# A change to a kernel

A Trainium2 kernel in Tile. Each change is traced through the code before it is run; then its result is given, and at the end why.

## The inputs

From the reference program:

~~~python
D_MODEL = 1024
BATCH = 1
SEQ = 256
DEPTH = 2
DA_HEADS = 4
DA_HEAD_DIM = 64
DA_WIDTH = DA_HEADS * 2 * DA_HEAD_DIM
MLA_HEADS = 4
MLA_Q_RANK = 256
MLA_KV_RANK = 128
MLA_NOPE_DIM = 64
MLA_ROPE_DIM = 32
MLA_V_DIM = 128
ROPE_THETA = 10000.0
AB_IN_WIDTH = 3 * DA_WIDTH + MLA_Q_RANK + MLA_KV_RANK + MLA_ROPE_DIM
AB_MIX_WIDTH = DA_WIDTH + MLA_HEADS * MLA_V_DIM
DIL_HEADS = 16
DIL_HEAD_DIM = 64
DIL_PATTERNS = ((128, 1), (512, 4), (2048, 16))
DIL_Q_BLOCK = 64
Q_BLOCK = 128
MOE_GROUPS = 4
MOE_EXPERTS_PER_GROUP = 8
MOE_EXPERTS = MOE_GROUPS * MOE_EXPERTS_PER_GROUP
MOE_TOP_K = 2
MOE_HIDDEN = 512
MOE_BLOCK = 256
N_EVEN = (DEPTH + 1) // 2
N_ODD = DEPTH // 2
DEEPNORM_ALPHA = (2 * DEPTH) ** 0.25
DEEPNORM_BETA = (8 * DEPTH) ** -0.25
NORM_EPS = 1e-5
kernel_name = 'hybrid_diff_mla_dilated_hmoe_encoder'
_drawn_inputs = setup_inputs
def setup_inputs(seed: int = 0) -> dict:
    key = jax.random.key(seed)
    ks = iter(jax.random.split(key, 32))
    def nrm(shape, scale):
        return jax.random.normal(next(ks), shape, jnp.float32) * scale
    def gain(shape):
        return 1.0 + nrm(shape, 0.02)
    d = D_MODEL
    dil_w = DIL_HEADS * DIL_HEAD_DIM
    return {
        'x': nrm((BATCH, SEQ, d), 1.0),
        'w_in_ab': nrm((N_EVEN, d, AB_IN_WIDTH), d ** -0.5),
        'lam_q1': nrm((N_EVEN, DA_HEAD_DIM), 0.1),
        'lam_k1': nrm((N_EVEN, DA_HEAD_DIM), 0.1),
        'lam_q2': nrm((N_EVEN, DA_HEAD_DIM), 0.1),
        'lam_k2': nrm((N_EVEN, DA_HEAD_DIM), 0.1),
        'diff_norm_g': gain((N_EVEN, 2 * DA_HEAD_DIM)),
        'mla_q_norm_g': gain((N_EVEN, MLA_Q_RANK)),
        'w_uq': nrm((N_EVEN, MLA_Q_RANK, MLA_HEADS * (MLA_NOPE_DIM + MLA_ROPE_DIM)), MLA_Q_RANK ** -0.5),
        'mla_kv_norm_g': gain((N_EVEN, MLA_KV_RANK)),
        'w_ukv': nrm((N_EVEN, MLA_KV_RANK, MLA_HEADS * (MLA_NOPE_DIM + MLA_V_DIM)), MLA_KV_RANK ** -0.5),
        'w_out_ab': nrm((N_EVEN, AB_MIX_WIDTH, d), AB_MIX_WIDTH ** -0.5 * DEEPNORM_BETA),
        'w_in_c': nrm((N_ODD, d, 3 * dil_w), d ** -0.5),
        'w_out_c': nrm((N_ODD, dil_w, d), dil_w ** -0.5 * DEEPNORM_BETA),
        'ln_mix_g': gain((DEPTH, d)),
        'ln_mix_b': nrm((DEPTH, d), 0.02),
        'moe_w_group': nrm((DEPTH, d, MOE_GROUPS), d ** -0.5),
        'moe_b_group': nrm((DEPTH, MOE_GROUPS), 0.01),
        'moe_w_route': nrm((DEPTH, d, MOE_EXPERTS), d ** -0.5),
        'moe_b_route': nrm((DEPTH, MOE_EXPERTS), 0.01),
        'moe_w_gate': nrm((DEPTH, MOE_EXPERTS, d, MOE_HIDDEN), d ** -0.5),
        'moe_w_up': nrm((DEPTH, MOE_EXPERTS, d, MOE_HIDDEN), d ** -0.5),
        'moe_w_down': nrm((DEPTH, MOE_EXPERTS, MOE_HIDDEN, d), MOE_HIDDEN ** -0.5 * DEEPNORM_BETA),
        'ln_ffn_g': gain((DEPTH, d)),
        'ln_ffn_b': nrm((DEPTH, d), 0.02),
    }
def setup_inputs(seed=0):
    import zlib
    import numpy as np
    out = dict(_drawn_inputs(seed))
    spreads = {}
    factors = {'lam_k2': 4.88,
     'diff_norm_g': 24.793,
     'mla_q_norm_g': 8.0,
     'mla_kv_norm_g': 8.0,
     'moe_b_group': 30.519,
     'moe_b_route': 15.868}
    for name, (base, spread) in spreads.items():
        noise = np.random.default_rng([zlib.crc32(name.encode()), seed]).standard_normal(out[name].shape)
        drawn = base * np.exp(spread * noise) if base else spread * noise
        out[name] = __import__('jax').numpy.asarray(drawn.astype(out[name].dtype))
    for name, factor in factors.items():
        out[name] = (out[name] * factor).astype(out[name].dtype)
    return out
~~~

## The kernel

This version passes the check below. Parts that the changes do not touch are left out, as marked.

~~~python
import math
from contextlib import ExitStack
import concourse.bass as bass
import concourse.tile as tile
from concourse import mybir
from concourse._compat import with_exitstack
F32 = mybir.dt.float32
F32R = mybir.dt.float32r
BF16 = mybir.dt.bfloat16
I32 = mybir.dt.int32
AF = mybir.ActivationFunctionType
OP = mybir.AluOpType
AX = mybir.AxisListType
PSUM = bass.MemoryType.PSUM
D = 1024
T = 256
KK = D // 128
HID = 512
GROUPS = 4
PER_GROUP = 8
EXPERTS = GROUPS * PER_GROUP
CAP = 64
SMALL = 32
FIXED = 4
HEAVY = 4
SORTED = EXPERTS - FIXED
BLOCKS = [(2, i) for i in range(0, FIXED + HEAVY, 2)]
BLOCKS += [(4, i) for i in range(FIXED + HEAVY, EXPERTS, 4)]
MAX_EXTRA = (2 * T) // (SMALL + 1)
ALPHA = (2 * 2) ** 0.25
EPS = 1e-5
LAM_INIT = 0.8 - 0.6 * math.exp(-0.3 * 0)
NEG = -1.0e30
RING = 16
PT_BUFS = 3
E_BUFS = 5
WH_BUFS = 3
LOOP_AFTER = len(BLOCKS) - 2
PIECE = 2048
AHEAD = 99
CLOCK = 60
EARLY = 5, 7
WO_ORDER = (0, 4, 1, 5, 2, 6, 3, 7), tuple(range(8))
CLOCK_START = 32
CLOCK_NEXT = 60
CLOCK_LAST = 18
DA_SLOPES = [(2.0 ** (-8.0 / 4)) ** (i + 1) for i in range(4)]
DIL_SLOPES = [(2.0 ** (-8.0 / 16)) ** (i + 1) for i in range(16)]
DA_SCALE = 64.0 ** -0.5
MLA_SCALE = 96.0 ** -0.5
DIL_SCALE = 64.0 ** -0.5
C_ID, C_COS, C_IOTA, C_D32, C_LT8, C_END = 0, 128, 384, 448, 480, 544
@with_exitstack
def trunk(ctx, tc, xT_d, x_d, wab_d, wla_d, wuq_d, wukv_d, woab_d, wc_d, wocd, wr_d, rb_d, gate_d, up_d, down_d,
          pv_d, lnrow_d, lam_d, const_d, tri_d, strip_d, out_d):
    nc = tc.nc
    cst = ctx.enter_context(tc.tile_pool(name="cst", bufs=1))
    ring = ctx.enter_context(tc.tile_pool(name="ring", bufs=RING))
    keep = ctx.enter_context(tc.tile_pool(name="keep", bufs=1))
    small = ctx.enter_context(tc.tile_pool(name="small", bufs=2))
    ps = ctx.enter_context(tc.tile_pool(name="ps", bufs=8, space=PSUM))
    def bank(name):
        return ps.tile([128, 512], F32, tag="bank", name=name)
    def piece(src, name):
        t = ring.tile([128, PIECE], F32, tag="w", name=name)
        nc.sync.dma_start(t, src)
        return t
    def piece_parts(parts, name):
        t = ring.tile([128, PIECE], F32, tag="w", name=name)
        for o, src in parts:
            nc.sync.dma_start(t[:, o:o + src.shape[-1]], src)
        return t
    def copy(i, out, in_):
        if i % 2:
            nc.scalar.activation(out, in_, AF.Copy)
        else:
            nc.vector.tensor_copy(out, in_)
    eps = cst.tile([128, 1], F32, name="eps")
    nc.vector.memset(eps, EPS)
    ones_b = cst.tile([128, 128], BF16, name="ones_b")
    nc.vector.memset(ones_b, 1.0)
    ones_f = cst.tile([128, 128], F32, name="ones_f")
    nc.vector.memset(ones_f, 1.0)
    nc.scalar.preload_act_table_set("natural_log_exp_and_others")
    def keep_clock(b, n):
        for i in range(n):
            nc.tensor.matmul(b[:, 0:128], lhsT=ones_b, rhs=ones_b, start=True, stop=True)
    keep_clock(bank("clk0"), CLOCK_START)
    xT = ring.tile([128, KK, T], F32, tag="w", name="xT0")
    la_w = [ring.tile([128, PIECE], F32, tag="w", name=f"wla{j}") for j in range(2)]
    for a, n in ((0, 1), (1, 1), (2, 2), (4, 2), (6, 2)):
        nc.sync.dma_start(xT[:, a:a + n], xT_d[:, a:a + n])
        o = a % 4 * 448
        nc.sync.dma_start(la_w[a // 4][:, o:o + n * 448], wla_d[:, a * 448:(a + n) * 448])
    pv = cst.tile([128, pv_d.shape[1]], F32, name="pv")
    nc.sync.dma_start(pv, pv_d)
    con = cst.tile([128, C_END], F32, name="con")
    tri = small.tile([128, 128], F32, name="tri_f", bufs=1)
    rb = cst.tile([128, 2, 36], F32, name="rb")
    wr = cst.tile([128, 2, KK, 36], F32, name="wr")
    xn_res = keep.tile([128, 2, D], F32, tag="x", name="x0")
    def load_late():
        nc.sync.dma_start(tri, tri_d)
        nc.sync.dma_start(rb, rb_d.partition_broadcast(128))
        nc.sync.dma_start(wr, wr_d)
        for c in range(2):
            nc.sync.dma_start(xn_res[:, c], x_d[c])
# ... lines 108 to 112 left out
    tri_b = cst.tile([128, 128], BF16, name="tri_b")
    def rstd_of(out, mean_sq, n):
        nc.scalar.activation(out, mean_sq, AF.Ln, bias=eps)
        nc.scalar.activation(out, out, AF.Exp, scale=-0.5)
    marks = {}
    def bias_strip(b, which):
        with ExitStack() as order:
            if "made" in marks:
                order.enter_context(tc.issue_after(marks["made"].ins))
            marks["strip"] = nc.gpsimd.dma_start(b, strip_d[which])
        return b
    def softmax_rows(pool, score, strip, scale, name):
        e = pool.tile([128, 2, T], F32, tag="e", name="e" + name, bufs=E_BUFS)
        st = pool.tile([128, 4], F32, tag="st", name="st" + name, bufs=8)
        if strip is not None:
            t = e
            for c in range(2):
                o = 128 - 128 * c
                nc.vector.tensor_tensor_reduce(t[:, c], score[:, c * T:(c + 1) * T], strip[:, o:o + T], 1.0, 0.0,
                                               OP.add, OP.max, st[:, c:c + 1])
        else:
            t = score.rearrange("p (c k) -> p c k", c=2)
            nc.vector.tensor_reduce(st[:, 0:2], t, axis=AX.X, op=OP.max)
        nc.vector.tensor_scalar(st[:, 0:2], st[:, 0:2], -scale, None, op0=OP.mult)
        for c in range(2):
            marks["exp"] = nc.scalar.activation(e[:, c], t[:, c], AF.Exp, bias=st[:, c:c + 1], scale=scale,
                                                accum_out=st[:, 2 + c:3 + c])
        return e, st
    def transposed(pool, p, name, i):
        pt = bank("pt" + name)
        ptv = pt.rearrange("p (k q) -> p k q", k=2)
        for c in range(2):
            for k in range(2):
                nc.tensor.transpose(ptv[:, k, c * 128:(c + 1) * 128], p[:, c, k * 128:(k + 1) * 128], ident)
        s = pool.tile([128, 2, T], F32, tag="pT", name="pT" + name, bufs=PT_BUFS)
        copy(i, s, ptv)
        return s
    def split_into(parts, src, low=nc.vector):
        high = nc.scalar.activation(parts[0], src, AF.Copy)
        marks["split"] = high, low.tensor_tensor(parts[1], src, parts[0].bitcast(F32), op=OP.subtract)
    def split(pool, src, name):
        parts = [pool.tile([128] + list(src.shape[1:]), F32R, tag=t, name=name + t, bufs=WH_BUFS) for t in ("wh", "wl")]
        split_into(parts, src)
        return parts
    def mm3(out, lhs, rhs, first, last):
        nc.tensor.matmul(out, lhsT=lhs[0], rhs=rhs[0], start=first, stop=False)
        nc.tensor.matmul(out, lhsT=lhs[0], rhs=rhs[1], start=False, stop=False)
        nc.tensor.matmul(out, lhsT=lhs[1], rhs=rhs[0], start=False, stop=last)
    class Jobs:
        def __init__(self):
            self.todo, self.made = [], []
        def put(self, prep, run):
            self.todo.append((prep, run))
        def next(self):
            while len(self.made) < 2 and self.todo:
                prep, run = self.todo.pop(0)
                self.made.append((prep(), run))
            made, run = self.made.pop(0)
            run(made)
    class OutProj:
        def __init__(self, pool, o, w_tiles, order):
            self.pool, self.o, self.w, self.order = pool, o, w_tiles, order
            self.acc, self.done = None, [[0, 0], [0, 0]]
        def prep(self, kk):
            i = self.order.index(kk)
            v = self.w[i // 2][:, i % 2 * 1024:i % 2 * 1024 + 1024]
            return [split(self.pool, v[:, h * 512:(h + 1) * 512], f"wo{kk}{h}") for h in range(2)]
        def prep_piece(self, j):
            parts = [ring.tile([128, PIECE], F32R, tag="w", name=f"wo{j}{n}") for n in "hl"]
            with tc.issue_after(marks["exp"].ins):
                for i in range(4):
                    split_into([p[:, i * 512:(i + 1) * 512] for p in parts], self.w[j][:, i * 512:(i + 1) * 512],
                               nc.gpsimd)
            return {self.order[2 * j + k]: [[p[:, (2 * k + h) * 512:(2 * k + h + 1) * 512] for p in parts] for h in range(2)]
                    for k in range(2)}
        def run(self, kk, w, cs=(0, 1), hs=(0, 1)):
            if self.acc is None:
                self.acc = [[bank(f"mix{c}{h}") for h in range(2)] for c in range(2)]
            for c in cs:
                sl = slice(c * 128, (c + 1) * 128)
                for h in hs:
                    n = self.done[c][h]
                    mm3(self.acc[c][h], [p[:, kk, sl] for p in self.o], w[h], n == 0, n == KK - 1)
                    self.done[c][h] += 1
        def keep_last(self, kks, ws):
            self.last = [(kk, ws[kk]) for kk in kks]
            return self
        def finish(self, c, h):
            for kk, w in self.last:
                self.run(kk, w, (c,), (h,))
            return self.acc[c][h]
    def load_rows(which):
        gb = keep.tile([128, 2, D], F32, tag="gb", name=f"gb{which}")
        for j in range(2):
            nc.gpsimd.dma_start(gb[:, j], lnrow_d[which, j:j + 1, :].partition_broadcast(128))
        return gb
    def moments(stt, c, which):
        mv = small.tile([128, 4], F32, tag="mv", name=f"mv{which}{c}")
        nc.vector.bn_aggr(mv[:, 0:2], stt)
        nc.vector.tensor_scalar(mv[:, 3:4], mv[:, 0:1], -1.0, None, op0=OP.mult)
        rstd_of(mv[:, 2:3], mv[:, 1:2], 1)
        nc.scalar.activation(mv[:, 3:4], mv[:, 3:4], AF.Copy, scale=mv[:, 2:3])
        return mv
    def stats(c, which):
        return small.tile([128, 2, 6], F32, tag="bn", name=f"bn{which}{c}")
    def carried(r, name):
        accs = {}
        for h in range(2):
            for c in range(2):
                accs[c, h] = bank(f"fin{name}{c}{h}")
                nc.tensor.matmul(accs[c, h], lhsT=ident, rhs=r[:, c, h * 512:(h + 1) * 512], start=True, stop=False)
        return accs
    def moments_of(accs, which):
        stt = [stats(c, which) for c in range(2)]
        mv = small.tile([128, 4, 2], F32, tag="mv2", name=f"mv2{which}")
        for h in range(2):
            for c in range(2):
                nc.vector.bn_stats(stt[c][:, h], accs[c, h])
        for c in range(2):
            nc.vector.bn_aggr(mv[:, 0:2, c], stt[c])
        rstd_of(mv[:, 2], mv[:, 1], 1)
        nc.vector.scalar_tensor_tensor(mv[:, 3], mv[:, 0], -1.0, mv[:, 2], op0=OP.mult, op1=OP.mult)
        return [[mv[:, i, c:c + 1] for i in range(4)] for c in range(2)]
    def centred(out, acc, mv):
        nc.scalar.activation(out, acc, AF.Identity, bias=mv[3], scale=mv[2])
    def scaled(out, r, mv):
        for h in range(2):
            sl = slice(h * 512, (h + 1) * 512)
            nc.vector.tensor_scalar(out[:, sl], r[:, sl], mv[:, 0:1], mv[:, 2:3], op0=OP.subtract, op1=OP.mult)
    def gcol(which, kk):
        g0 = 8 + 16 * which + kk
        return pv[:, g0:g0 + 1], pv[:, g0 + 8:g0 + 9]
    def affine_col(i, out, src, which, kk):
        g, bb = gcol(which, kk)
        if i % 2:
            nc.scalar.activation(out, src, AF.Identity, bias=bb, scale=g)
        else:
            nc.vector.tensor_scalar(out, src, g, bb, op0=OP.mult, op1=OP.add)
    def columns(out, r, c, k4, which):
        b = bank(f"tr{which}{c}{k4}")
        for k in range(4):
            kk = 4 * k4 + k
            nc.tensor.transpose(b[:, k * 128:(k + 1) * 128], r[:, c, kk * 128:(kk + 1) * 128], ident)
        nc.scalar.activation(out, b.rearrange("p (k t) -> p k t", k=4), AF.Copy)
    def affine_rows(x, gb):
        made = [nc.gpsimd.tensor_tensor(x[:, c], x[:, c], gb[:, j], op=op)
                for c in range(2) for j, op in enumerate((OP.mult, OP.add))]
        return made[0], made[2]
    def behind(later, earlier):
        tc.add_manual_dep(later.ins, earlier.ins.name,
                          mybir.DependencyInfo(mybir.DependencyClass.Sync, mybir.DependencyReason.DATA), reason="behind")
    wrb = cst.tile([128, KK, 36], F32, name="wrb")
    wsum = cst.tile([128, 72], F32, name="wsum")
    def prepare_router(layer, after):
        g0 = 8 + 32 * layer
        g, bb = [pv[:, o:o + KK][:, :, None].to_broadcast([128, KK, 36]) for o in (g0, g0 + 8)]
        with tc.issue_after(marks["strip"].ins):
            nc.gpsimd.tensor_tensor(wrb, wr[:, layer], bb, op=OP.mult)
            nc.gpsimd.tensor_tensor(wr[:, layer], wr[:, layer], g, op=OP.mult)
        with tc.issue_after(after.ins):
            if layer == 0:
                nc.vector.tensor_copy(tri_b, tri)
# ... lines 275 to 280 left out
    def mixer_norm(pool, op, x_in, r, layer):
        which = 2 * layer
        clk = bank(f"clk{layer}")
        keep_clock(clk, 1)
        lg_ps = []
        rT = [pool.tile([128, KK, 128], F32, tag=f"y{c}", name=f"rT{layer}{c}", bufs=1) for c in range(2)]
        stt = [stats(c, which) for c in range(2)]
        mvs = []
        def residual(c, h):
            sl = slice(h * 512, (h + 1) * 512)
            nc.vector.scalar_tensor_tensor(r[:, c, sl], x_in[:, c, sl], ALPHA, op.finish(c, h),
                                           op0=OP.mult, op1=OP.add)
            marks["res"] = nc.vector.bn_stats(stt[c][:, h], r[:, c, sl])
        def turned(c, k4):
            columns(rT[c][:, 4 * k4:4 * k4 + 4], r, c, k4, which)
        def logits(c, k4):
            if k4 == 0:
                lg_ps.append(bank(f"lg{layer}{c}"))
            for kk in range(4 * k4, 4 * k4 + 4):
                last = nc.tensor.matmul(lg_ps[c][:, 0:36], lhsT=rT[c][:, kk], rhs=wr[:, layer, kk],
                                        start=kk == 0, stop=kk == KK - 1)
            return last
        residual(0, 0)
        residual(0, 1)
        mvs.append(moments(stt[0], 0, which))
        turned(0, 0)
        turned(0, 1)
# ... lines 308 to 312 left out
        logits(0, 1)
        mvs.append(moments(stt[1], 1, which))
        logits(1, 0)
        return lg_ps, mvs, logits(1, 1), clk
    def halves(r, mvs, xh, xl):
        for c in range(2):
            if c == 0:
                scaled(r[:, c], r[:, c], mvs[c])
            for h in range(2):
                sl = slice(h * 512, (h + 1) * 512)
                if c:
                    with tc.issue_after(high.ins):
                        centred(r[:, c, sl], r[:, c, sl], [mvs[c][:, i:i + 1] for i in range(4)])
                high = nc.scalar.activation(xh[:, c, sl], r[:, c, sl], AF.Copy)
                low = nc.gpsimd.tensor_tensor(xl[:, c, sl], r[:, c, sl], xh[:, c, sl].bitcast(F32), op=OP.subtract)
        return low
    def route(pool, lg_ps, mvs, layer):
        v = nc.vector
        def t(shape, name, dt=F32):
            return pool.tile([128] + shape, dt, tag="rt_" + name, name=f"{name}{layer}", bufs=1)
        lg, gsel, f8, r8 = t([2, 36], "lg"), t([2, 4], "gsel"), t([2, 8], "f8"), t([2, 8], "r8")
        key, cmax, gd = t([2, 32], "key"), t([2], "cmax"), t([2], "gd")
        M = t([2, 32], "M", BF16)
        rk = [bank(f"rk{layer}{c}") for c in range(2)]
        def groups(a):
            return a.rearrange("p (g e) -> p g e", g=4)
        def spread(a):
            return a[:, None, :].to_broadcast([128, 4, 8])
        def chosen(c):
            return gsel[:, c, :, None].to_broadcast([128, 4, 8])
        for c in range(2):
            mv = mvs[c]
            with tc.issue_after(marks["f8" if c else "res"].ins):
                v.scalar_tensor_tensor(lg[:, c], wsum[:, 36:72], mv[:, 0:1], lg_ps[c][:, 0:36],
                                       op0=OP.mult, op1=OP.add)
# ... lines 348 to 354 left out
            v.tensor_tensor(fs, groups(lg[:, c, 4:36]), chosen(c), op=OP.mult)
            marks["f8"] = v.tensor_reduce(f8[:, c], fs.rearrange("p g e -> p e g"), axis=AX.X, op=OP.add)
            sh = [128, 8, 8]
            x = t([8, 2, 8], "x8")
# ... lines 359 to 396 left out
        def ordered(W):
# ... lines 398 to 401 left out
            big = pool.tile([128, n, n], F32, tag="y0", name=f"big{layer}", bufs=1)
# ... lines 403 to 405 left out
            one = pool.tile([128, n, n], F32, tag="y1", name=f"one{layer}", bufs=1)
# ... lines 407 to 429 left out
            n_i = t([1], "n_i", I32)
            marks["ordered"] = v.tensor_copy(n_i, n_f)
            return ids, out, extra, lite, n_i
        return key, weights_of, ordered
    def select(pool, keys, ne, cap, name, step=2):
        sel = pool.tile([128, 2, ne, cap], F32R, tag="sel", name="sel" + name)
        for c in range(0, 2, step):
            sh = [128, step, ne, cap]
            marks["sel"] = nc.vector.tensor_tensor(sel[:, c:c + step], iota[:, None, None, 0:cap].to_broadcast(sh),
                                    keys[:, c:c + step, :, None].to_broadcast(sh), op=OP.is_equal)
        return sel.rearrange("p c e s -> p c (e s)")
    def slot_side(pool, sel, ws, ne, cap, name):
        n = ne * cap
        b = bank("slot" + name)
        for c in range(2):
            nc.tensor.matmul(b[0:n, 0:ne], lhsT=sel[:, c].bitcast(F32), rhs=ws[:, c], start=c == 0, stop=c == 1)
        for c in range(2):
            nc.tensor.transpose(b[0:n, 128 * (c + 1):128 * (c + 2)], sel[:, c].bitcast(F32), ident)
        wcol = pool.tile([128, 1], F32, tag="wcol", name="wcol" + name)
        for s in range(ne):
            nc.vector.tensor_copy(wcol[cap * s:cap * s + cap], b[cap * s:cap * s + cap, s:s + 1])
        selT = pool.tile([128, 256], F32R, tag="selT", name="selT" + name)
        nc.scalar.activation(selT[0:n], b[0:n, 128:384], AF.Copy)
        return wcol, selT, b
    def gather(xg, parts, which, sel, n, name, k2s=range(KK // 2)):
        for k2 in k2s:
            b = bank("xg" + name)
            for k in range(2):
                kk = 2 * k2 + k
                for c in range(2):
                    for j in range(2):
                        nc.tensor.matmul(b[:, k * n:(k + 1) * n], lhsT=parts[j][:, c, kk * 128:(kk + 1) * 128],
                                         rhs=sel[:, c], start=c + j == 0, stop=c + j == 2)
            for k in range(2):
                kk = 2 * k2 + k
                affine_col(k2 % 2, xg[:, kk], b[:, k * n:(k + 1) * n], which, kk)
    def hidden(pool, g_ps, u_ps, n, name):
        h = pool.tile([128, HID], F32, tag="h", name="h" + name, bufs=1)
        marks["silu"] = nc.scalar.activation(h[0:n], g_ps[0:n], AF.Silu)
        nc.vector.tensor_tensor(h[0:n], h[0:n], u_ps[0:n], op=OP.mult)
        hT = pool.tile([128, 4, 128], F32, tag="hT", name="hT" + name)
        b = bank("hT" + name)
        bv = b.rearrange("p (k s) -> p k s", k=4)
        for k in range(4):
            turn = nc.tensor.transpose(bv[:, k, 0:n], h[0:n, k * 128:(k + 1) * 128], ident[0:n, 0:n])
        nc.vector.tensor_copy(hT[:, :, 0:n], bv[:, :, 0:n])
        return hT, turn
    def combine(pool, y_ps, side, n, r, name, first=False, accs=None):
        wcol, selT, _ = side
        yh = pool.tile([128, 2, 512], F32R, tag="y0", name="yh" + name, bufs=1)
        yl = pool.tile([128, 2, 512], F32R, tag="y1", name="yl" + name, bufs=1)
        for h in range(2):
            last = nc.scalar.activation(yh[0:n, h], y_ps[h][0:n], AF.Copy, scale=wcol[0:n])
            nc.vector.scalar_tensor_tensor(yl[0:n, h], y_ps[h][0:n], wcol[0:n], yh[0:n, h].bitcast(F32),
                                           op0=OP.mult, op1=OP.subtract)
# ... lines 485 to 499 left out
    moe_w = [{}, {}]
    def load_block(ws, layer, p, upto=99, ids=None):
        w = ws.setdefault(p, {})
        ne, first = BLOCKS[p]
        which = ws.setdefault(("at", p), {})
        for i in range(len(w), min(upto, 6 * ne)):
# ... lines 506 to 515 left out
            else:
                w[j, e, o] = piece(src, name)
    def expert_block(pool, layer, p, ws, xg, side, r, fetch):
        name = f"_{layer}_{p}"
        ne = BLOCKS[p][0]
# ... lines 521 to 547 left out
    def extra_block(pool, layer, parts, key, W, extra, lite, r):
        name = f"_x{layer}"
        v = nc.vector
        oh = pool.tile([128, 32], F32, tag="x_oh", name="x_oh")
        v.tensor_scalar(oh, extra, 0.0, None, op0=OP.is_gt)
        v.tensor_tensor(oh, oh, desc32, op=OP.mult)
        dm = pool.tile([128, 2], F32, tag="x_dm", name="x_dm")
        v.tensor_reduce(dm[:, 0:1], oh, axis=AX.X, op=OP.max)
        v.tensor_scalar(oh, oh, dm[:, 0:1], None, op0=OP.is_equal)
        eid = pool.tile([128, 1], I32, tag="x_eid", name="x_eid")
        v.tensor_scalar(eid, dm[:, 0:1], -1.0, float(EXPERTS), op0=OP.mult, op1=OP.add)
        ohb = oh[:, None, :].to_broadcast([128, 2, 32])
        pr = pool.tile([128, 2, 2, 32], F32, tag="x_pr", name="x_pr")
        v.tensor_tensor(pr[:, 0], key, ohb, op=OP.mult)
        v.tensor_tensor(pr[:, 1], W, ohb, op=OP.mult)
        col = pool.tile([128, 2, 2, 1], F32, tag="x_col", name="x_col")
        v.tensor_reduce(col, pr, axis=AX.X, op=OP.add)
        rem = pool.tile([128, 32], F32, tag="x_rem", name="x_rem")
# ... lines 566 to 575 left out
        xg = pool.tile([128, KK, CAP], F32, tag="x_xg", name="x_xg", bufs=1)
        gather(xg, parts, 2 * layer, sel, CAP, name)
        def piece(src, q):
            w = pool.tile([128, 1024], F32, tag=f"y{q % 2}", name="x_w", bufs=1)
            nc.gpsimd.dma_start(w, src[layer, bass.ds(e, 1), :, q * 1024:(q + 1) * 1024].rearrange("o p n -> (o p) n"))
            return w
# ... lines 582 to 597 left out
    def moe(layer, acc, x_in, xn, after):
        with tc.tile_pool(name=f"moe{layer}", bufs=2) as pool:
            xh = pool.tile([128, 2, D], F32R, name=f"xh{layer}", bufs=1)
            xl = keep.tile([128, 2, D], F32R, tag="xT", name=f"xl{layer}")
            if xn is None:
                xn = keep.tile([128, 2, D], F32, tag="r", name=f"r{layer}")
            lg_ps, mvs, last_lg, clk = mixer_norm(pool, acc, x_in, xn, layer)
            parts = (xh, xl)
            key, weights_of, ordered = route(pool, lg_ps, mvs, layer)
            low = halves(xn, mvs, xh, xl)
            gb = load_rows(2 * layer)
            r = xn
            ws = moe_w[layer]
            load_block(ws, layer, 0)
            W = ids = None
            for q in range(len(BLOCKS) // 2):
                name = f"_{layer}_q{q}"
                ne, first = BLOCKS[2 * q]
                cap = 128 // ne
                if first < FIXED:
                    keys = key[:, :, first:first + 2 * ne]
                else:
                    keys = keyS[:, :, first - FIXED:first - FIXED + 2 * ne]
                sel = select(pool, keys, 2 * ne, cap, name, 1 if q == 0 else 2)
                xg = keep.tile([128, KK, 4 * CAP], F32, tag=("x", "gb")[q % 2], name="xg" + name)
                def fetch(k2s):
                    gather(xg, parts, 2 * layer, sel, 4 * CAP, name, k2s)
                fetch(range(2 if q == 0 else 4))
                if q == 0:
                    with tc.issue_after(marks["sel"].ins):
                        W = weights_of()
                        ids, (keyS, WS), extra, lite, n_i = ordered(W)
                    with tc.issue_after(low.ins):
                        for first in affine_rows(r, gb):
                            behind(first, marks["ordered"])
                for p in (2 * q, 2 * q + 1):
                    if p + 1 < len(BLOCKS):
                        load_block(ws, layer, p + 1, AHEAD if p == LOOP_AFTER else 99, ids)
                    o = 128 * (p % 2)
                    at = BLOCKS[p][1]
                    def side():
                        w = W[:, :, at:at + ne] if at < FIXED else WS[:, :, at - FIXED:at - FIXED + ne]
                        return slot_side(pool, sel[:, :, o:o + 128], w, ne, cap, f"_{layer}_{p}")
                    last, accs = expert_block(pool, layer, p, ws.pop(p), xg, side, r, fetch)
                    if p == LOOP_AFTER:
                        n = nc.values_load(n_i[0:1, 0:1], min_val=0, max_val=MAX_EXTRA)
                        with tc.If(n > 0):
                            with tc.For_i(0, n):
                                extra_block(pool, layer, parts, key, W, extra, lite, r)
                        load_block(ws, layer, p + 1, 99, ids)
                if q == 0:
                    with tc.issue_after(last_lg.ins):
                        keep_clock(clk, CLOCK)
            nxt = after()
            with tc.issue_after(marks["silu"].ins):
                nc.scalar.preload_act_table_set("natural_log_exp_and_others")
        return nxt, r, accs
    def out_columns(name):
        t = [ring.tile([128, PIECE], F32R, tag="w", name=f"{name}{j}").rearrange("p (k t) -> p k t", k=KK)
             for j in range(2)]
        def put(kk, src):
            nc.scalar.activation(t[0][:, kk], src, AF.Copy)
            return nc.vector.tensor_tensor(t[1][:, kk], src, t[0][:, kk].bitcast(F32), op=OP.subtract)
        return t, put
    def qk_job(pool, jobs, x, w, keep_, key, j, scale, name, made=None):
        v = made or w.rearrange("p (k n) -> p k n", k=KK)[:, :, 128 * j:128 * j + 128]
        def prep():
            if made:
                return [[p[:, 8 * j + 4 * i:8 * j + 4 * i + 4] for p in made] for i in range(2)]
            return [split(pool, v[:, 4 * i:4 * i + 4], f"{name}h{i}") for i in range(2)]
        def run(ws):
            if j == 0:
                keep_[key] = pool.tile([128, 2, T], F32, tag="qk", name=name, bufs=2)
            b = bank(name)
            for kk in range(KK):
                mm3(b[:, 0:T], [p[:, kk % 4] for p in ws[kk // 4]], [p[:, kk] for p in x], kk == 0, kk == KK - 1)
            if j:
                with tc.issue_after(marks["hold"][-1].ins):
                    nc.vector.tensor_copy(keep_[key][:, 1], b[:, 0:T])
            else:
                nc.scalar.activation(keep_[key][:, 0], b[:, 0:T], AF.Copy, scale=scale)
        jobs.put(prep, run)
    def v_job(pool, jobs, x, w, i, out, banks, name):
        v = w.rearrange("p (k n) -> p k n", k=4)
        def prep():
            with ExitStack() as order:
                for m in marks.get("hold", ()) if i < 2 else ():
                    order.enter_context(tc.issue_after(m.ins))
                return [split(pool, v[:, k], f"{name}h{i}{k}") for k in range(2 * (i % 2), 2 * (i % 2) + 2)]
        def run(ws):
            if i == 0:
                banks.extend(bank(f"{name}{c}") for c in range(2))
            for c in range(2):
                for k in range(2):
                    kk = 2 * i + k
                    mm3(banks[c], [p[:, kk, c * 128:(c + 1) * 128] for p in x], ws[k], kk == 0, kk == KK - 1)
            if i == 3:
                for c in range(2):
                    copy(c, out[:, c], banks[c])
        jobs.put(prep, run)
    def heads_ab(pool, xT):
        lam = cst.tile([128, 2], F32, name="lam")
        lamv = pool.tile([128, 256], F32, tag="e", name="lamv", bufs=E_BUFS)
        nlam = cst.tile([128, 1], F32, name="nlam")
        dg = pool.tile([128, 1], F32, name="dg")
        nc.vector.tensor_scalar(dg, pv[:, 0:1], 1.0 - LAM_INIT, None, op0=OP.mult)
        o_parts, put_out = out_columns("oT")
        vab = keep.tile([128, 2, 2, 512], F32, tag="gb", name="vab")
        qkm = keep.tile([128, 2, 4, T], F32, tag="r", name="qkm")
        xh = ring.tile([128, KK, T], F32R, tag="w", name="xh0")
        xl = keep.tile([128, KK, T], F32R, tag="xT", name="xl0")
        x = (xh, xl)
        cqkv = [bank(f"cqkv{j}") for j in range(4)]
        for k2 in range(4):
            if k2:
                ks = slice(2 * k2, 2 * k2 + 2)
                split_into((xh[:, ks], xl[:, ks]), xT[:, ks])
            w = la_w[k2 // 2][:, k2 % 2 * 896:k2 % 2 * 896 + 896].rearrange("p (k n) -> p k n", k=2)
            for k in range(2):
                kk = 2 * k2 + k
                with ExitStack() as order:
                    if k2 == 0:
                        split_into((xh[:, kk], xl[:, kk]), xT[:, kk])
                        for m in marks["split"]:
                            order.enter_context(tc.issue_after(m.ins))
                    lp = split(pool, w[:, k], f"wlah{kk}")
                xr = [p[:, kk] for p in x]
# ... lines 725 to 731 left out
        mla = ring.tile([128, PIECE], F32, tag="w", name="mla")
# ... lines 733 to 735 left out
        def qk_jobs(h):
            w = qk_w[0] if h == 0 else piece(wab_d[h], f"wqk{h}")
            for j in range(2):
                qk_job(pool, jobs, x, w, qks, h, j, DA_SCALE, f"qk{h}{j}")
# ... lines 740 to 745 left out
        load_late()
        wo = [piece(woab_d[j], f"wo{j}") for j in range(4)]
        def diff_scores(h):
            qk = qks[h]
# ... lines 750 to 755 left out
            o = 1280 + 384 * (h % 2)
            strip = bias_strip(mla[:, o:o + 384], h)
            e1, st1 = softmax_rows(pool, sc[0], strip, 1.0, f"a{h}")
            e2, st2 = softmax_rows(pool, sc[1], strip, 1.0, f"b{h}")
            nc.vector.reciprocal(st1[:, 2:4], st1[:, 2:4])
            nc.vector.reciprocal(st2[:, 2:4], st2[:, 2:4])
# ... lines 762 to 767 left out
        def apply(pT, va, h, name):
            b = bank(name)
            for k in range(2):
                nc.tensor.matmul(b[:, 0:T], lhsT=va[:, k, h * 128:(h + 1) * 128], rhs=pT[:, k],
                                 start=k == 0, stop=k == 1)
            return b
        pts, pvs, rss = {}, {}, {}
        def diff_pv(va, h):
            pvs[h] = apply(pts[h], va, h, f"o{h}")
            sq = pool.tile([128, T], F32, tag="sq", name=f"osq{h}", bufs=2)
            nc.scalar.activation(sq, pvs[h][:, 0:T], AF.Square, scale=128.0 ** -0.5)
            rss[h] = sq
        def diff_norm(h):
            b = bank(f"oms{h}")
            nc.tensor.matmul(b[:, 0:T], lhsT=ones_f, rhs=rss[h], start=True, stop=True)
            rs = pool.tile([128, T], F32, tag="rs", name=f"ors{h}", bufs=2)
            rstd_of(rs, b[:, 0:T], T)
            nc.vector.scalar_tensor_tensor(rs, pvs[h][:, 0:T], dg, rs, op0=OP.mult, op1=OP.mult)
            return put_out(h, rs)
# ... lines 787 to 789 left out
        QM, KM = qkm[:, 0], qkm[:, 1]
        def rope(out, b, name):
            tm = ropes
            nc.vector.tensor_tensor(tm[64:96, 0], b[64:96, 0:T], cosin[64:96], op=OP.mult)
            nc.vector.tensor_tensor(tm[64:96, 1], b[96:128, 0:T], cosin[96:128], op=OP.mult)
            nc.vector.tensor_tensor(out, tm[64:96, 0], tm[64:96, 1], op=OP.add)
        def rms_cols(srcs, out, gains, name):
            b = bank(name)
            for j, s in enumerate(srcs):
                sq = pool.tile([128, T], F32, tag="sq", name=f"{name}sq{j}", bufs=2)
                nc.scalar.activation(sq, s[:, 0:T], AF.Square, scale=(128.0 * len(srcs)) ** -0.5)
                nc.tensor.matmul(b[:, 0:T], lhsT=ones_f, rhs=sq, start=j == 0, stop=j == len(srcs) - 1)
            rs = pool.tile([128, T], F32, tag="rs", name=name + "rs", bufs=2)
            rstd_of(rs, b[:, 0:T], T)
            for j, s in enumerate(srcs):
                last = nc.vector.scalar_tensor_tensor(out[j], s[:, 0:T], pv[:, gains + j:gains + j + 1], rs,
                                                      op0=OP.mult, op1=OP.mult)
            marks["rms"] = last,
        jobs.next()
        rms_cols(cq, [cqT[:, 0], cqT[:, 1]], 1, "cqms")
        rms_cols([ckv], [ckvT], 3, "ckvms")
        marks["hold"] = marks["rms"]
        rope(KM[64:96, 0], kr, "kr_t")
        for h in range(1, 4):
            nc.gpsimd.tensor_copy(KM[64:96, h], KM[64:96, 0])
        jobs.next()
        lq = lw[:, 0:1024].rearrange("p (k h n) -> p k h n", k=2, h=4)
# ... lines 817 to 830 left out
        def mla_scores(h):
            b = bank(f"scm{h}")
            for c in range(2):
                nc.tensor.matmul(b[:, c * T:(c + 1) * T], lhsT=QM[0:96, h, c * 128:(c + 1) * 128], rhs=KM[0:96, h],
                                 start=True, stop=True)
            e, st = softmax_rows(pool, b, None, MLA_SCALE, f"m{h}")
            nc.vector.reciprocal(st[:, 2:4], st[:, 2:4])
            for c in range(2):
                nc.vector.tensor_scalar(e[:, c], e[:, c], st[:, 2 + c:3 + c], None, op0=OP.mult)
            return e
        def mla_pv(h):
            b = apply(pts["m", h], vb, h, f"om{h}")
            return put_out(4 + h, b[:, 0:T])
# ... lines 844 to 849 left out
        def t_diff(h):
            pts[h] = transposed(pool, ed[h], f"d{h}", h)
        def t_mla(h):
            pts["m", h] = transposed(pool, em[h], f"m{h}", h)
        op = OutProj(pool, o_parts, wo, WO_ORDER[0])
        def out_job(kk):
            jobs.put(lambda: op.prep(kk), lambda w: op.run(kk, w))
# ... lines 857 to 888 left out
        em[2] = mla_scores(2)
        ed[3] = diff_scores(3)
        jobs.next()
        diff_pv(va, 2)
        em[3] = mla_scores(3)
        jobs.next()
        prepare_router(0, diff_norm(2))
        t_diff(3)
        t_mla(2)
        jobs.next()
        load_block(moe_w[0], 0, 0, EARLY[0])
        ws = op.prep_piece(3)
        diff_pv(va, 3)
        mla_pv(2)
        t_mla(3)
        jobs.next()
        diff_norm(3)
        jobs.next()
        mla_pv(3)
        jobs.next()
        return op.keep_last([7, 3], ws)
    def heads_c(pool, x, ws, res, gb):
        qk_w, v_w, wo, made = ws
        o_parts, put_out = out_columns("oTc")
        va = keep.tile([128, 2, D], F32, tag="gb", name="vc")
        jobs, qks = Jobs(), {}
        vbanks = [[], []]
        def qk_jobs(p):
            for j in range(2):
                qk_job(pool, jobs, x, qk_w[p], qks, p, j, DIL_SCALE, f"qkc{p}{j}",
                       None if p else made)
        def v_jobs(h):
            for i in range(4):
                v_job(pool, jobs, x, v_w[2 * h + i // 2], i, va[:, :, h * 512:(h + 1) * 512], vbanks[h], f"vc{h}")
        qk_jobs(0)
        v_jobs(0)
        for p in range(1, 4):
            qk_jobs(p)
        v_jobs(1)
        for p in range(4, 8):
            qk_jobs(p)
        op = OutProj(pool, o_parts, wo, WO_ORDER[1])
        def out_job(kk):
            jobs.put(lambda: op.prep(kk), lambda w: op.run(kk, w))
        for kk in range(6):
            out_job(kk)
        def scores(p):
            qk = qks[p]
            sc = [bank(f"scc{p}{s}") for s in range(2)]
            for c in range(2):
                for s in range(2):
                    nc.tensor.matmul(sc[s][:, c * T:(c + 1) * T],
                                     lhsT=qk[64 * s:64 * s + 64, 0, c * 128:(c + 1) * 128],
                                     rhs=qk[64 * s:64 * s + 64, 1], start=True, stop=True)
            es = []
            for s in range(2):
                hd = 2 * p + s
                strip = pool.tile([128, 384], F32, tag="strip", name=f"stripc{hd}", bufs=2)
                bias_strip(strip, 4 + hd)
                e, st = softmax_rows(pool, sc[s], strip, 1.0, f"c{hd}")
                nc.vector.reciprocal(st[:, 2:4], st[:, 2:4])
                for c in range(2):
                    nc.vector.tensor_scalar(e[:, c], e[:, c], st[:, 2 + c:3 + c], None, op0=OP.mult)
                es.append(e)
            return es
        pts = {}
        def transposes(p):
            pts[p] = [transposed(pool, es[p][s], f"c{p}{s}", s) for s in range(2)]
        def attend(p):
            b = bank(f"oc{p}")
            for k in range(2):
                for s in range(2):
                    nc.tensor.matmul(b[64 * s:64 * s + 64, 0:T], lhsT=va[:, k, 128 * p + 64 * s:128 * p + 64 * s + 64],
                                     rhs=pts[p][s][:, k], start=k == 0, stop=k == 1)
            return put_out(p, b[:, 0:T])
        es = {}
        for i in range(4):
            jobs.next()
        es[0] = scores(0)
        with tc.issue_after(marks["strip"].ins):
            for first in affine_rows(res, gb):
                behind(first, marks["hold"][1])
        jobs.next()
        jobs.next()
        for p in range(1, 8):
            jobs.next()
            if p > 1:
                transposes(p - 2)
            jobs.next()
            if p > 1:
                mark = attend(p - 2)
            es[p] = scores(p)
            if p == 3:
                for i in range(4):
                    jobs.next()
                prepare_router(1, mark)
        transposes(6)
        jobs.next()
        jobs.next()
        attend(6)
        load_block(moe_w[1], 1, 0, EARLY[1])
        ws = op.prep_piece(3)
        transposes(7)
        jobs.next()
        jobs.next()
        attend(7)
        jobs.next()
        jobs.next()
        return op.keep_last([6, 7], ws)
    with tc.tile_pool(name="mix0", bufs=1) as pool:
        acc = heads_ab(pool, xT)
    def load_c():
        qk, v = {}, []
        qk[0] = piece(wc_d[0], "wqkc0")
        made = [ring.tile([128, 2 * KK, 128], F32R, tag="w", name=f"wqkc0{n}") for n in "hl"]
        w = qk[0].rearrange("p (k n) -> p k n", k=KK)
        for j in range(2):
            for i in range(2):
                src = w[:, 4 * i:4 * i + 4, 128 * j:128 * j + 128]
                split_into([p[:, 8 * j + 4 * i:8 * j + 4 * i + 4] for p in made], src, nc.gpsimd)
        marks["made"] = marks["split"][1]
        v += [piece(wc_d[8 + i], f"wvc{i}") for i in range(2)]
        for p in range(1, 4):
# ... lines 1012 to 1015 left out
        return qk, v, [piece(wocd[j], f"woc{j}") for j in range(4)], made
    ws, x, accs = moe(0, acc, xn_res, None, load_c)
    with tc.tile_pool(name="mix1", bufs=1) as pool:
        xl = keep.tile([128, KK, T], F32R, tag="xT", name="xl1")
        xh = keep.tile([128, KK, T], F32R, tag="x", name="xh1")
        with tc.issue_after(marks["fin"].ins):
            keep_clock(bank("clkn"), CLOCK_NEXT)
        mvs = moments_of(accs, 1)
        for h in range(2):
            sl = slice(h * 512, (h + 1) * 512)
            nc.vector.tensor_scalar(x[:, 0, sl], accs[0, h], mvs[0][0], mvs[0][2], op0=OP.subtract, op1=OP.mult)
            centred(x[:, 1, sl], accs[1, h], mvs[1])
            for k2 in (2 * h, 2 * h + 1):
                b = bank(f"tr1{k2}")
                t = pool.tile([128, 2, T], F32, tag="e", name=f"xt1{k2}", bufs=E_BUFS)
                ks = slice(2 * k2, 2 * k2 + 2)
                for k in range(2):
                    kk = 2 * k2 + k
                    for c in range(2):
                        nc.tensor.transpose(b[:, k * T + c * 128:k * T + (c + 1) * 128],
                                            x[:, c, kk * 128:(kk + 1) * 128], ident)
                for k in range(2):
                    affine_col(k2, t[:, k], b[:, k * T:(k + 1) * T], 1, 2 * k2 + k)
                split_into((xh[:, ks], xl[:, ks]), t)
        marks["hold"] = marks["split"]
        acc = heads_c(pool, (xh, xl), ws, x, load_rows(1))
    _, r, accs = moe(1, acc, x, x, lambda: None)
    gb = load_rows(3)
    mvs = moments_of(accs, 3)
    for h in range(2):
        sl = slice(h * 512, (h + 1) * 512)
        for c in range(2):
            o, mv = r[:, c, sl], mvs[c]
            if (c, h) == (1, 0):
                centred(o, accs[c, h], mv)
                for j, op in enumerate((OP.mult, OP.add)):
                    nc.gpsimd.tensor_tensor(o, o, gb[:, j, sl], op=op)
            else:
                nc.vector.scalar_tensor_tensor(o, accs[c, h], mv[0], gb[:, 0, sl], op0=OP.subtract, op1=OP.mult)
                nc.vector.scalar_tensor_tensor(o, o, mv[2], gb[:, 1, sl], op0=OP.mult, op1=OP.add)
            (nc.sync, nc.scalar)[c].dma_start(out_d[c, :, sl], o)
def _shape_constants(np):
    con = np.zeros((128, C_END), np.float32)
    con[:, C_ID:C_ID + 128] = np.eye(128, dtype=np.float32)
    d = np.arange(384)[None, :] - 128 - np.arange(128)[:, None]
    n = np.zeros(d.shape, np.int64)
    for window, step in ((128, 1), (512, 4), (2048, 16)):
# ... lines 1063 to 1077 left out
def _layout(np, i):
    f = {k: np.asarray(v) for k, v in i.items()}
    def rows(w, parts):
        k = w.shape[0] // 128
        w = w.reshape(k, 128, w.shape[1])
        return np.concatenate([w[:, :, a:b] for a, b in parts], 2).transpose(1, 0, 2).reshape(128, -1)
    x = f["x"][0]
    xT = x.T.reshape(KK, 128, T).transpose(1, 0, 2)
    w = f["w_in_ab"][0]
    qk = [rows(w, [(s * 512 + 128 * h, s * 512 + 128 * h + 128) for s in (0, 1)]) for h in range(4)]
# ... lines 1088 to 1095 left out
    wukv = rows(f["w_ukv"][0], [(192 * h, 192 * h + 64) for h in range(4)]
                + [(192 * h + 64, 192 * h + 192) for h in range(4)])
    def pieces(w, order):
        return w.reshape(8, 128, D)[list(order)].reshape(4, 2, 128, D).transpose(0, 2, 1, 3).reshape(4, 128, 2048)
    w = f["w_in_c"][0]
    wc = [rows(w, [(s * 1024 + 128 * p, s * 1024 + 128 * p + 128) for s in (0, 1)]) for p in range(8)]
# ... lines 1102 to 1118 left out
    con, tri, strips = _shape_constants(np)
    named = dict(xT=xT, x=x.reshape(2, 128, D), wab=wab, wla=la, wuq=wuq, wukv=wukv, woab=pieces(f["w_out_ab"][0], WO_ORDER[0]),
                 wc=np.stack(wc), woc=pieces(f["w_out_c"][0], WO_ORDER[1]), wr=wr, rb=rb, gate=g, up=u, down=dn, pv=pv,
                 lnrow=lnrow, lam=lam, con=con, tri=tri, strips=strips)
    return {k: np.ascontiguousarray(v) for k, v in named.items()}
def kernel(**inputs):
# ... lines 1125 to 1130 left out
    for k, a in named.items():
        arrays[f"in_{k}_dram"] = a
        args.append(nc.dram_tensor(f"in_{k}_dram", a.shape, mybir.dt.from_np(a.dtype), kind="ExternalInput").ap())
    args.append(nc.dram_tensor("out_0_dram", (2, 128, D), F32, kind="ExternalOutput").ap())
    with tile.TileContext(nc) as tc:
        trunk(tc, *args)
    r = run_bass_kernel_spmd(nc, [arrays], core_ids=[0])
    return r.results[0]["out_0_dram"].reshape(1, T, D)
~~~

## The check

Each version is built for the chip and then run in the instruction-level simulator with its race detector on. The run must end, and the outputs must be finite and agree with the reference within bounds. A version can fail by a data race, a semaphore race, a deadlock, NaN or inf, wrong values, a read of memory that it has not written, or a refusal by the build. The simulator fills memory that was never written with NaN and refuses most reads of bytes that still belong to an earlier tile. Tile gives a tile its slot at its first write; tiles of one tag take their slots in the order in which the code first writes them, while other ready work may be reordered; a deadlock over slots is found when the kernel is built.

## Change 1, to the kernel above

~~~diff
--- before.py
+++ after.py
@@ -170,7 +170,8 @@
             made, run = self.made.pop(0)
             run(made)
     class OutProj:
-        def __init__(self, pool, o, w_tiles, order):
+        def __init__(self, pool, o, w_tiles, order, low=nc.gpsimd):
+            self.low = low
             self.pool, self.o, self.w, self.order = pool, o, w_tiles, order
             self.acc, self.done = None, [[0, 0], [0, 0]]
         def prep(self, kk):
@@ -182,7 +183,7 @@
             with tc.issue_after(marks["exp"].ins):
                 for i in range(4):
                     split_into([p[:, i * 512:(i + 1) * 512] for p in parts], self.w[j][:, i * 512:(i + 1) * 512],
-                               nc.gpsimd)
+                               self.low)
             return {self.order[2 * j + k]: [[p[:, (2 * k + h) * 512:(2 * k + h + 1) * 512] for p in parts] for h in range(2)]
                     for k in range(2)}
         def run(self, kk, w, cs=(0, 1), hs=(0, 1)):
@@ -927,7 +928,7 @@
         v_jobs(1)
         for p in range(4, 8):
             qk_jobs(p)
-        op = OutProj(pool, o_parts, wo, WO_ORDER[1])
+        op = OutProj(pool, o_parts, wo, WO_ORDER[1], nc.vector)
         def out_job(kk):
             jobs.put(lambda: op.prep(kk), lambda w: op.run(kk, w))
         for kk in range(6):
@@ -948,7 +949,7 @@
                 e, st = softmax_rows(pool, sc[s], strip, 1.0, f"c{hd}")
                 nc.vector.reciprocal(st[:, 2:4], st[:, 2:4])
                 for c in range(2):
-                    nc.vector.tensor_scalar(e[:, c], e[:, c], st[:, 2 + c:3 + c], None, op0=OP.mult)
+                    marks["scale"] = nc.vector.tensor_scalar(e[:, c], e[:, c], st[:, 2 + c:3 + c], None, op0=OP.mult)
                 es.append(e)
             return es
         pts = {}
@@ -965,9 +966,6 @@
         for i in range(4):
             jobs.next()
         es[0] = scores(0)
-        with tc.issue_after(marks["strip"].ins):
-            for first in affine_rows(res, gb):
-                behind(first, marks["hold"][1])
         jobs.next()
         jobs.next()
         for p in range(1, 8):
@@ -978,6 +976,10 @@
             if p > 1:
                 mark = attend(p - 2)
             es[p] = scores(p)
+            if p == 7:
+                with tc.issue_after(marks["strip"].ins):
+                    for first in affine_rows(res, gb):
+                        behind(first, marks["scale"])
             if p == 3:
                 for i in range(4):
                     jobs.next()
~~~

### Trace

**Step 1, the hunks.**
- Hunk 1: `OutProj.__init__` gains `low=nc.gpsimd` and stores `self.low`. No buffer changes.
- Hunk 2: `prep_piece` passes `self.low` to `split_into`. It touches the F32R ring tiles (tag "w") and `self.w[j]`.
- Hunk 3: in `heads_c`, `OutProj` receives `nc.vector`.
- Hunk 4: `marks["scale"]` records the last `tensor_scalar` on `e[:, c]` in `scores`, tag "e".
- Hunk 5: `affine_rows(res, gb)` after `scores(0)` is removed, together with its edge from `marks["strip"]` and its dependency on `marks["hold"][1]`.
- Hunk 6: the same call appears after `scores(7)`, behind `marks["scale"]`. It touches `res` (keep, tag "r") and `gb` (keep, tag "gb").

**Step 2, the default argument.** Does `low=nc.gpsimd` resolve? `nc = tc.nc` stands at the top of `trunk`, before the class, and the default is evaluated at the `def`. It resolves. The `heads_ab` call passes four arguments and keeps gpsimd.

**Step 3, the engine of the low half.** `prep_piece(3)` in `heads_c` now runs `low.tensor_tensor(parts[1], src, parts[0].bitcast(F32), op=OP.subtract)` on VectorE. Output, source and high half are SBUF tiles `[128, 512]`, all starting at partition 0, so the differing-quadrant hazard does not arise. `split` uses the same instruction with `low=nc.vector`, also with an F32R output. Both parts are first written in the same order as before: ScalarE writes `parts[0]`, then the new engine writes `parts[1]`. The `issue_after(marks["exp"].ins)` block adds an edge to each instruction inside it, and the marked exp was traced earlier in `scores(7)`. This closes.

**Step 4, the new name.** `marks["scale"]` is set in every pass of `scores`; at p == 7 it holds s = 1, c = 1 of head 15. It is read after `es[p] = scores(p)`, so the name exists. `marks["strip"]` there is the DMA of head 15's strip. Both names are written before they are read.

**Step 5, the tiles of tag "gb".** The `keep` pool has `bufs=1`, so tag "gb" has one slot. `heads_c(pool, (xh, xl), ws, x, load_rows(1))` first traces the two DMAs that write `gb1`. Inside, `va = keep.tile([128, 2, D], F32, tag="gb", name="vc")` asks for the same slot, taken at its first write. Where does that write come?

The job list begins `qk_jobs(0)` (2 jobs) and `v_jobs(0)` (4 jobs). The loop `for i in range(4): jobs.next()` runs qk00, qk01, v0 and v1. After `scores(0)`, two more `jobs.next()` run v2 and v3. At i == 3, `copy(c, out[:, c], banks[c])` writes `va[:, c, 0:512]`, its first write. Before the change, `affine_rows(res, gb)`, the only reader of `gb1`, was traced between `scores(0)` and v2, so the slot could be freed ahead of v3's copies. Now that reader is traced after `scores(7)`.

**Step 6, can gb1 be released before its new reader?** A tile's release depends on all its accessors. The reads `gb[:, j]` in `affine_rows` are four gpsimd instructions, now held by three things: the issue edge from head 15's strip DMA, `behind(first, marks["scale"])` for the first instruction of each c, and the chain through `x[:, c]`. So `va`'s first write waits for `gb1`'s release, which waits for head 15's last scaling. Could `scores(7)` run without `va`? If it could, a scheduler free to reorder might still find an order. The slots decide this.

**Step 7, tag "e", five slots.** The four `xt1` tiles come first and are freed by `split_into` without touching `va`. Counting the score tiles from 1:
- `scores(0)` makes 1, 2.
- `scores(1)` makes 3, 4.
- `scores(2)` makes 5, 6.
- `scores(3)` makes 7, 8.
- `scores(4)` makes 9, 10.
- `scores(7)` makes 15, 16.

With five slots, tile 9 requires tile 4 to be freed. Tile 4 is `es[1][1]`, whose last reads are the PE transposes in `transposes(1)`.

**Step 8, tag "pT", three slots.** Each `transposed` call puts its transposes into a bank, then copies that bank to a pT tile. `transposes(0)` makes pT 1, 2 and `transposes(1)` makes pT 3, 4. The copy to pT 4 needs pT 1 freed, and its last reader is the matmul in `attend(0)`: `lhsT=va[:, k, ...]`, `rhs=pts[p][s][:, k]`. The PE transposes themselves read `es` and need only a bank, so tile 4 can be freed before its pT copy. Step 7 alone therefore does not give a cycle through pT; the banks must be followed.

**Step 9, PSUM banks.** Tag "bank" has eight slots for all names, taken in code order. v_job's `vc00` and `vc01` banks hold `va`'s data until the blocked copies, so two of the eight stay occupied. `scores(1)` takes two more and frees them at its exps. At p = 2, `transposes(0)` takes two banks and frees them by its copies to pT 1, 2. `attend(0)` takes bank `oc0`; its first write is a matmul reading `va`, which is unwritten while the copies wait. Later bank tiles, `scc2*` included, are first written after `oc0` in code order. So `scores(2)` cannot write its score banks before `attend(0)` has begun, and neither can `scores(7)`. A single tag's first-write order is enough here. Even without it, `transposes(1)` would hold one bank behind pT 4, and the pT tiles that `attend(0)` reads could not be freed either.

**Step 10, the ring closes.** `copy` into `va` waits for `gb1`'s slot. `gb1` waits for `affine_rows`. That waits for `marks["scale"]` of `scores(7)`. This waits for the banks `scc7*`, first written after `oc0`. `oc0` waits for `va`. No engine's speed breaks this ring, because slot release, data dependency and tag order are all fixed. Could `gb1` and `va` sit in different slots? `bufs=1` and the same tag rule it out.

**Step 11, remaining places.** `res` is written by `affine_rows` and next read in `moe(1, acc, x, x, ...)`, traced after `heads_c`. The dropped wait on `marks["hold"][1]` only placed the call, and the transposes' reads of `x` are tracked dependencies. Neither adds a race.

**Step 12, weighing.** The engine change for the low half is harmless. The moved `affine_rows` keeps the single "gb" slot occupied past the first write of `va`, on which the later scores depend. This cycle is certain on every schedule and is met when the build allocates slots, before any value is computed. The hidden lines of `load_c` and `prepare_router` lie outside the ring. The forecast is a deadlock over slots, found at build.

Verdict before the run: it deadlocks (chance of passing: 2 in 100).

### Result

The version deadlocked.

~~~text
DeadlockException: Deadlock detected!
Tile vc_3987 (needed by I-4162, InstActivation from kernel.py::75) is waiting for a slot of tag 'gb' of pool 'keep' (bufs=1); all of that tag's slots are held by gb1_3982.
Tile stripc6_4478 (needed by I-4479, InstDMACopy from kernel.py::122) is waiting for a slot of tag 'strip' of pool 'mix1' (bufs=2); all of that tag's slots are held by stripc4_4358, stripc5_4370.
Tile qkc31h1wh_4386 (needed by I-4388, InstActivation from kernel.py::151) is waiting for a slot of tag 'wh' of pool 'mix1' (bufs=3); all of that tag's slots are held by qkc30h0wh_4311, qkc30h1wh_4315, qkc31h0wh_4382.
If the tiles on a line above must be live at the same time, raise bufs= for their tag or give some of them another tag.
  line 1137, in kernel: with tile.TileContext(nc) as tc:
~~~

## Trying a fix

Steps 5 and 10 found it: `vc_3987` waits for tag 'gb' (bufs=1), held by `gb1_3982`. The stripc6 and qkc31h1wh lines follow from that wait. Placing `gb1` in the ring keeps the late `affine_rows` call without needing another 8 KiB buffer.

~~~diff
--- before.py
+++ after.py
@@ -203,6 +203,6 @@
                 self.run(kk, w, (c,), (h,))
             return self.acc[c][h]
-    def load_rows(which):
-        gb = keep.tile([128, 2, D], F32, tag="gb", name=f"gb{which}")
+    def load_rows(which, pool=keep, tag="gb"):
+        gb = pool.tile([128, 2, D], F32, tag=tag, name=f"gb{which}")
         for j in range(2):
             nc.gpsimd.dma_start(gb[:, j], lnrow_d[which, j:j + 1, :].partition_broadcast(128))
@@ -1041,5 +1041,5 @@
                 split_into((xh[:, ks], xl[:, ks]), t)
         marks["hold"] = marks["split"]
-        acc = heads_c(pool, (xh, xl), ws, x, load_rows(1))
+        acc = heads_c(pool, (xh, xl), ws, x, load_rows(1, ring, "w"))
     _, r, accs = moe(1, acc, x, x, lambda: None)
     gb = load_rows(3)
~~~

`va` no longer waits for `gb1`. Both ring and `gb1` tiles hold 2048 floats, so space is unchanged. The risk is ring pressure: 18 `load_c` tiles plus `gb1` make 19, but `wqkc0` and the two `made` tiles are freed by the first jobs, leaving 16. Near the end, two outputs, four `wo`, `gb1`, likely seven expert pieces and two prepared halves also make 16. Left-out loads are the remaining doubt. Chance of passing: 88 in 100.

The patched version passed the check.

The run confirms that moving `gb1` out of "gb" cures the fault, keeping the late `affine_rows` and VectorE low halves; it was not run on a chip. It gives up one of 16 ring slots, held until `affine_rows` has read it. The forecast's "`wqkc0` and the two `made` tiles are freed by the first jobs" is false for `wqkc0`: its last readers are the splits in `load_c`. Its "18 `load_c` tiles" rests partly on left-out lines, so the run does not prove that count. The `stripc6` line is more than a follower: the moved call is issued after the strip DMA of head 15, and that DMA's tile comes after `stripc6` in the same tag, so this wait also lies on the ring.

## Why change 1 failed

Banks of one tag are first written in code order, a stated rule of Tile's slots, so once `oc0` waits for `va`, the later score banks wait too. A late reader of `gb1`, the tile ahead of `va` in the single "gb" slot, therefore must not depend on those scores.

In the passing kernel `affine_rows` stood before the sixth job, behind `marks["hold"][1]` and the last strip DMA of `scores(0)`, neither of which needs `va`.

On a chip. The build stops while the instructions are being ordered, so no program exists and nothing reaches a chip.

The trace in hindsight. The forecast was right, and for the real cause. Steps 5, 6, 9 and 10 decided it.

Step 3's "adds an edge to each instruction inside it" is too wide. `issue_after` gives the edge to instructions on the mark's engine; `marks["exp"]` is a ScalarE activation, so the VectorE subtractions get none.

Step 9 says that `scores(1)` "frees them at its exps". With a strip, `t = e`, so `tensor_tensor_reduce` is the last reader of the score bank and the exps read `e`. Neither slip touches the ring of waits.

Step 12 placed the hidden lines of `load_c` and `prepare_router` outside that ring without seeing them. The message settles the "gb" wait and the patched version's pass bears it out; no "bank" line is printed, so the `oc0` link stays likely.

To carry over. When the last reader of a tile in a single-slot tag is moved later, find the next tile of that tag and check whether anything the moved reader now waits for depends, through data, an ordering edge, a slot that must be released or same-tag write order, on that next tile.
